# A change to a kernel

A Trainium2 kernel in Tile. Each change is traced through the code before it is run; then its result is given, and at the end why.

## The inputs

From the reference program:

~~~python
D_MODEL = 2048
BATCH = 1
SEQ = 256
DEPTH = 2
N_HEADS = 16
HEAD_DIM = D_MODEL // N_HEADS
D_FF = 4 * D_MODEL
N_META = 16
BLOCK = 128
N_A_LAYERS = DEPTH // 2
N_B_LAYERS = DEPTH - N_A_LAYERS
RMS_EPS = 1e-6
FGATE_BIAS_LO = 1.0
FGATE_BIAS_HI = 6.0
kernel_name = "yoco_fox_stickbreak_hybrid"
_drawn_inputs = setup_inputs
def setup_inputs(seed: int = 0) -> dict:
    key = jax.random.key(seed)
    ks = jax.random.split(key, 16)
    f32 = jnp.float32
    d_in_scale = D_MODEL ** -0.5
    x = jax.random.normal(ks[0], (BATCH, SEQ, D_MODEL), f32)
    meta_tokens = jax.random.normal(ks[1], (N_META, D_MODEL), f32)
    norm_attn = 1.0 + 0.02 * jax.random.normal(ks[2], (DEPTH, D_MODEL), f32)
    norm_mlp = 1.0 + 0.02 * jax.random.normal(ks[3], (DEPTH, D_MODEL), f32)
    w_up = jax.random.normal(ks[4], (DEPTH, D_MODEL, D_FF), f32) * d_in_scale
    w_down = jax.random.normal(ks[5], (DEPTH, D_FF, D_MODEL), f32) * (D_FF ** -0.5)
    fox_w_in = jax.random.normal(ks[6], (N_A_LAYERS, D_MODEL, 3 * D_MODEL + N_HEADS), f32) * d_in_scale
    fox_b_f = (jnp.linspace(FGATE_BIAS_LO, FGATE_BIAS_HI, N_HEADS, dtype=f32)[None, :]
               + 0.1 * jax.random.normal(ks[7], (N_A_LAYERS, N_HEADS), f32))
    fox_w_o = jax.random.normal(ks[8], (N_A_LAYERS, D_MODEL, D_MODEL), f32) * d_in_scale
    kv_norm = 1.0 + 0.02 * jax.random.normal(ks[9], (D_MODEL,), f32)
    w_kv = jax.random.normal(ks[10], (D_MODEL, 2 * D_MODEL), f32) * d_in_scale
    sb_w_q = jax.random.normal(ks[11], (N_B_LAYERS, D_MODEL, D_MODEL), f32) * d_in_scale
    sb_w_o = jax.random.normal(ks[12], (N_B_LAYERS, D_MODEL, D_MODEL), f32) * d_in_scale
    final_norm = 1.0 + 0.02 * jax.random.normal(ks[13], (D_MODEL,), f32)
    return {"x": x, "meta_tokens": meta_tokens, "norm_attn": norm_attn, "norm_mlp": norm_mlp,
            "w_up": w_up, "w_down": w_down, "fox_w_in": fox_w_in, "fox_b_f": fox_b_f,
            "fox_w_o": fox_w_o, "kv_norm": kv_norm, "w_kv": w_kv, "sb_w_q": sb_w_q,
            "sb_w_o": sb_w_o, "final_norm": final_norm}
def setup_inputs(seed=0):
    import zlib
    import numpy as np
    out = dict(_drawn_inputs(seed))
    spreads = {}
    factors = {'norm_attn': 4.969, 'kv_norm': 6.2, 'final_norm': 7.708, 'norm_mlp': 3.262}
    for name, (base, spread) in spreads.items():
        noise = np.random.default_rng([zlib.crc32(name.encode()), seed]).standard_normal(out[name].shape)
        drawn = base * np.exp(spread * noise) if base else spread * noise
        out[name] = __import__('jax').numpy.asarray(drawn.astype(out[name].dtype))
    for name, factor in factors.items():
        out[name] = (out[name] * factor).astype(out[name].dtype)
    return out
~~~

## The kernel

This version passes the check below. Lines that stand in the diff are not repeated here, as marked.

~~~python
import math
from contextlib import ExitStack
import concourse.bass as bass
import concourse.tile as tile
from concourse import mybir
from concourse._compat import with_exitstack
from concourse.masks import make_identity
F32 = mybir.dt.float32
F32R = mybir.dt.float32r
BF16 = mybir.dt.bfloat16
AF = mybir.ActivationFunctionType
ALU = mybir.AluOpType
AX = mybir.AxisListType
P = 128
D = 2048
NC = D // P
M = 16
S = 256
T = M + S
EPS = 1e-6
BIG = 1.0e30
QSCALE = 1.0 / math.sqrt(P)
N_FF = 4
G_A0, G_M0, G_KV, G_A1, G_M1, G_FIN = range(6)
@with_exitstack
def yoco_kernel(ctx: ExitStack, tc: tile.TileContext, hT_in, gains, b_f, w_f, w_qkv0, w_o0, w_up, w_dn,
                w_kv, w_q1, w_o1, outT):
    nc = tc.nc
    const = ctx.enter_context(tc.tile_pool(name="const", bufs=1))
    wraw = ctx.enter_context(tc.tile_pool(name="wraw", bufs=3))
    wspl = ctx.enter_context(tc.tile_pool(name="wspl", bufs=3))
    xs = ctx.enter_context(tc.tile_pool(name="xs", bufs=2))
    tmp = ctx.enter_context(tc.tile_pool(name="tmp", bufs=2))
    att = ctx.enter_context(tc.tile_pool(name="att", bufs=2))
    pacc = ctx.enter_context(tc.tile_pool(name="pacc", bufs=4, space=bass.MemoryType.PSUM))
    patt = ctx.enter_context(tc.tile_pool(name="patt", bufs=4, space=bass.MemoryType.PSUM))
    nc.scalar.preload_act_table_set("natural_log_exp_and_others")
# ... lines 38 to 79 stand in the diff
        return hi, lo
    def split_chunk(sp, gi, c, t0):
        hi, lo = sp
        g = g_sb[:, gi, c:c + 1]
        nc.scalar.activation(hi[:, c, t0:], hT[:, c, t0:], AF.Copy, scale=g)
        nc.vector.scalar_tensor_tensor(out=lo[:, c, t0:], in0=hT[:, c, t0:], scalar=g,
                                       in1=hi[:, c, t0:].bitcast(F32), op0=ALU.mult, op1=ALU.subtract)
    class Norm:
        def __init__(self, label, t0):
            self.label, self.t0 = label, t0
            self.acc = tmp.tile([P, T], F32, tag="ssq", bufs=1, name=f"ssq_{label}")
        def add(self, c):
            t0 = self.t0
            if c == 0:
                nc.scalar.activation(self.acc[:, t0:], hT[:, c, t0:], AF.Square)
                return
            sq = tmp.tile([P, T], F32, tag="sq", name=f"sq_{self.label}_{c}")
            nc.scalar.activation(sq[:, t0:], hT[:, c, t0:], AF.Square)
            nc.vector.tensor_tensor(out=self.acc[:, t0:], in0=self.acc[:, t0:], in1=sq[:, t0:], op=ALU.add)
        def finish(self):
            n = T - self.t0
            ps = patt.tile([P, 512], F32, tag="patt", name=f"pms_{self.label}")
            nc.tensor.matmul(ps[:, :n], mean_w, self.acc[:, self.t0:], start=True, stop=True)
            a = tmp.tile([P, T], F32, tag="rs_a", bufs=1, name=f"rs_a_{self.label}")
            y = tmp.tile([P, T], F32, tag="rs_y", bufs=1, name=f"rs_y_{self.label}")
            t = tmp.tile([P, T], F32, tag="rs_t", bufs=1, name=f"rs_t_{self.label}")
            r = tmp.tile([P, T], F32, tag="rstd", name=f"rstd_{self.label}")
            nc.vector.tensor_scalar(a[:, :n], ps[:, :n], EPS, None, op0=ALU.add)
            nc.scalar.activation(y[:, :n], a[:, :n], AF.Ln)
            nc.scalar.activation(y[:, :n], y[:, :n], AF.Exp, scale=-0.5)
            nc.vector.tensor_tensor(out=t[:, :n], in0=y[:, :n], in1=y[:, :n], op=ALU.mult)
            nc.vector.tensor_tensor(out=t[:, :n], in0=t[:, :n], in1=a[:, :n], op=ALU.mult)
            nc.vector.tensor_scalar(t[:, :n], t[:, :n], -0.5, 1.5, op0=ALU.mult, op1=ALU.add)
# ... lines 113 to 119 stand in the diff
        accs = [pacc.tile([P, 512], F32, tag="acc", name=f"acc_{u}_{m}") for m in range(4)]
# ... lines 121 to 127 stand in the diff
                wlo = wspl.tile([P, 2, 512], F32R, tag="wlo", name=f"wlo_{u}_{kb}_{hf}")
                src = raw[:, 2 * hf:2 * hf + 2, :]
                nc.scalar.activation(whi, src, AF.Copy)
                nc.vector.tensor_tensor(out=wlo, in0=src, in1=whi.bitcast(F32), op=ALU.subtract)
                parts.append((whi, wlo))
            order = [(kc, m) for kc in range(4) for m in range(4)]
            if kb == 3:
                order = [(kc, m) for m in range(4) for kc in range(4)]
            for kc, m in order:
                whi, wlo = parts[kc // 2]
                k = 4 * kb + kc
                wh = whi[:, kc % 2, m * P:(m + 1) * P]
                wl = wlo[:, kc % 2, m * P:(m + 1) * P]
                first = kb == 0 and kc == 0
                last = kb == 3 and kc == 3
                nc.tensor.matmul(accs[m][:, :n], wh, hi[:, k, t0:], start=first, stop=False)
                nc.tensor.matmul(accs[m][:, :n], wh, lo[:, k, t0:], start=False, stop=False)
                nc.tensor.matmul(accs[m][:, :n], wl, hi[:, k, t0:], start=False, stop=last)
                if last:
                    evac(m, accs[m][:, :n])
    def residual_add(c, acc, t0):
# ... lines 149 to 182 stand in the diff
        nc.gpsimd.memset(f_k, -1.0)
# ... lines 184 to 260 stand in the diff
        for g in range(4):
            def evac(m, acc, g=g):
                c = 4 * g + m
                residual_add(c, acc, t0)
# ... lines 265 to 272 stand in the diff
                def evac(m, acc, g=g):
# ... lines 274 to 357 stand in the diff
            ob = wraw.tile([P, 4, 512], F32, tag="raw", name=f"ob_{c}")
        nc.vector.scalar_tensor_tensor(out=ob[:, c % 4, :S], in0=hT[:, c, M:], scalar=g_sb[:, G_FIN, c:c + 1],
                                       in1=rstd[:, M:], op0=ALU.mult, op1=ALU.mult)
        if c % 4 == 3:
            nc.sync.dma_start(outT[:, c - 3:c + 1, :], ob[:, :, :S])
def _blocks(w):
    import numpy as np
    n = w.shape[1] // 512
    b = w.reshape(4, 4, P, n, 512).transpose(3, 0, 2, 1, 4)
    return np.ascontiguousarray(b).reshape(n, 4, P, 2048)
def _feature_major(a):
    return a.T.reshape(NC, P, a.shape[0]).transpose(1, 0, 2)
def kernel(x, meta_tokens, norm_attn, norm_mlp, w_up, w_down, fox_w_in, fox_b_f, fox_w_o, kv_norm, w_kv,
           sb_w_q, sb_w_o, final_norm):
    import numpy as np
    import concourse.bacc as bacc
    from concourse.bass_utils import run_bass_kernel_spmd
    f = np.asarray
    x, meta_tokens, norm_attn, norm_mlp = f(x), f(meta_tokens), f(norm_attn), f(norm_mlp)
    w_up, w_down, fox_w_in, w_kv = f(w_up), f(w_down), f(fox_w_in), f(w_kv)
    gains = np.stack([norm_attn[0], norm_mlp[0], f(kv_norm), norm_attn[1], norm_mlp[1], f(final_norm)])
    qkv = _blocks(fox_w_in[0][:, :3 * D]).reshape(3, 4, 4, P, 2048)
    kv = _blocks(w_kv).reshape(2, 4, 4, P, 2048)
    arrays = {
        "hT_in": _feature_major(np.concatenate([meta_tokens, x[0]], axis=0)),
        "gains": gains.reshape(6, NC, P).transpose(2, 0, 1),
        "b_f": f(fox_b_f).reshape(NC, 1),
        "w_f": fox_w_in[0][:, 3 * D:].reshape(NC, P, NC).transpose(1, 0, 2),
        "w_qkv0": qkv.transpose(1, 0, 2, 3, 4).reshape(12, 4, P, 2048),
        "w_o0": _blocks(f(fox_w_o)[0]),
        "w_up": np.stack([_blocks(w).reshape(4, 4, 4, P, 2048) for w in w_up]),
        "w_dn": np.stack([[_blocks(w[i * D:(i + 1) * D]) for i in range(N_FF)] for w in w_down]),
        "w_kv": kv.transpose(1, 0, 2, 3, 4).reshape(8, 4, P, 2048),
        "w_q1": _blocks(f(sb_w_q)[0]),
        "w_o1": _blocks(f(sb_w_o)[0]),
    }
    arrays = {k: np.ascontiguousarray(v) for k, v in arrays.items()}
    nc = bacc.Bacc("TRN2", target_bir_lowering=False, num_devices=1)
# ... lines 396 to 402 stand in the diff
    return np.ascontiguousarray(got.transpose(2, 1, 0).reshape(1, S, D))
~~~

## The check

Each version is built for the chip and then run in the instruction-level simulator with its race detector on. The run must end, and the outputs must be finite and agree with the reference within bounds. A version can fail by a data race, a semaphore race, a deadlock, NaN or inf, wrong values, a read of memory that it has not written, or a refusal by the build. The simulator fills memory that was never written with NaN and refuses most reads of bytes that still belong to an earlier tile. Tile gives a tile its slot at its first write; tiles of one tag take their slots in the order in which the code first writes them, while other ready work may be reordered; a deadlock over slots is found when the kernel is built.

## Change 1, to the kernel above

~~~diff
--- before.py
+++ after.py
@@ -38,42 +38,46 @@
     hT = const.tile([P, NC, T], F32, name="hT")
     g_sb = const.tile([P, 6, NC], F32, name="g_sb")
     nc.scalar.dma_start(g_sb, gains)
-    for c in range(0, NC, 4):
-        nc.scalar.dma_start(hT[:, c:c + 4, :], hT_in[:, c:c + 4, :])
     bf_sb = const.tile([NC, 1], F32, name="bf_sb")
-    nc.scalar.dma_start(bf_sb, b_f)
     wf_sb = const.tile([P, NC, NC], F32, name="wf_sb")
-    nc.scalar.dma_start(wf_sb, w_f)
     ident = const.tile([P, P], F32, name="ident")
     make_identity(nc, ident)
     mean_w = const.tile([P, P], F32, name="mean_w")
     nc.vector.memset(mean_w, 1.0 / D)
     nones = const.tile([P, P], F32, name="nones")
     nc.vector.memset(nones, -1.0)
+    nones_r = const.tile([P, P], F32R, name="nones_r")
+    nc.vector.tensor_copy(nones_r, nones)
     ntri = const.tile([P, P], F32, name="ntri")
     nc.gpsimd.memset(ntri, -1.0)
     nc.gpsimd.affine_select(out=ntri, in_=ntri, compare_op=ALU.is_ge, fill=0.0, base=0,
                             pattern=[[-1, P]], channel_multiplier=1)
+    ntri_r = const.tile([P, P], F32R, name="ntri_r")
+    nc.vector.tensor_copy(ntri_r, ntri)
     maskA = const.tile([P, 416], F32, name="maskA")
     nc.gpsimd.memset(maskA, 0.0)
     nc.gpsimd.affine_select(out=maskA[:, 0:144], in_=maskA[:, 0:144], compare_op=ALU.is_ge, fill=BIG,
                             base=M, pattern=[[-1, 144]], channel_multiplier=1)
     nc.gpsimd.affine_select(out=maskA[:, 144:416], in_=maskA[:, 144:416], compare_op=ALU.is_ge, fill=BIG,
                             base=M + P, pattern=[[-1, T]], channel_multiplier=1)
-    maskM = const.tile([M, 4, M], F32, name="maskM")
+    maskM = const.tile([64, 4, 32], F32, name="maskM")
     nc.gpsimd.memset(maskM, 0.0)
     nc.gpsimd.affine_select(out=maskM, in_=maskM, compare_op=ALU.is_ge, fill=BIG, base=0,
-                            pattern=[[0, 4], [-1, M]], channel_multiplier=1)
-    maskB = const.tile([P, 416], F32, name="maskB")
+                            pattern=[[-M, 4], [-1, 32]], channel_multiplier=1)
+    nc.gpsimd.affine_select(out=maskM, in_=maskM, compare_op=ALU.is_ge, fill=BIG, base=M - 1,
+                            pattern=[[M, 4], [0, 32]], channel_multiplier=-1)
+    maskB = const.tile([P, 400], F32, name="maskB")
     nc.gpsimd.memset(maskB, 0.0)
     nc.gpsimd.affine_select(out=maskB[:, 0:256], in_=maskB[:, 0:256], compare_op=ALU.is_gt, fill=-BIG,
                             base=M, pattern=[[1, 256]], channel_multiplier=-1)
     nc.gpsimd.affine_select(out=maskB[:, 256:400], in_=maskB[:, 256:400], compare_op=ALU.is_gt, fill=-BIG,
                             base=0, pattern=[[1, 144]], channel_multiplier=-1)
-    nc.gpsimd.affine_select(out=maskB[:, 400:416], in_=maskB[:, 400:416], compare_op=ALU.is_gt, fill=-BIG,
-                            base=112, pattern=[[1, 16]], channel_multiplier=-1)
-    nc.gpsimd.affine_select(out=maskB[:, 400:416], in_=maskB[:, 400:416], compare_op=ALU.is_ge, fill=-BIG,
-                            base=-112, pattern=[[0, 16]], channel_multiplier=1)
+    maskC = const.tile([64, 4, M], F32, name="maskC")
+    nc.gpsimd.memset(maskC, 0.0)
+    nc.gpsimd.affine_select(out=maskC, in_=maskC, compare_op=ALU.is_gt, fill=-BIG, base=0,
+                            pattern=[[M, 4], [1, M]], channel_multiplier=-1)
+    nc.gpsimd.affine_select(out=maskC, in_=maskC, compare_op=ALU.is_ge, fill=-BIG, base=0,
+                            pattern=[[-M, 4], [0, M]], channel_multiplier=1)
     def new_split(label):
         hi = xs.tile([P, NC, T], F32R, tag="xhi", name=f"xhi_{label}")
         lo = xs.tile([P, NC, T], F32R, tag="xlo", name=f"xlo_{label}")
@@ -113,7 +117,7 @@
             nc.vector.tensor_tensor(out=r[:, self.t0:], in0=y[:, :n], in1=t[:, :n], op=ALU.mult)
             return r
     uid = [0]
-    def gemm_group(wblk, sp, t0, evac):
+    def gemm_group(wblk, sp, t0, evac, before={}, fine=False):
         hi, lo = sp
         uid[0] += 1
         u = uid[0]
@@ -121,7 +125,14 @@
         n = T - t0
         for kb in range(4):
             raw = wraw.tile([P, 4, 512], F32, tag="raw", name=f"raw_{u}_{kb}")
-            nc.sync.dma_start(raw, wblk[kb].rearrange("p (k c) -> p k c", k=4))
+            src_w = wblk[kb].rearrange("p (k c) -> p k c", k=4)
+            if kb in before:
+                before[kb]()
+            if fine and kb == 0:
+                nc.sync.dma_start(raw[:, 0:2], src_w[:, 0:2])
+                nc.sync.dma_start(raw[:, 2:4], src_w[:, 2:4])
+            else:
+                nc.sync.dma_start(raw, src_w)
             parts = []
             for hf in range(2):
                 whi = wspl.tile([P, 2, 512], F32R, tag="whi", name=f"whi_{u}_{kb}_{hf}")
@@ -149,34 +160,80 @@
         nc.vector.tensor_tensor(out=hT[:, c, t0:], in0=acc, in1=hT[:, c, t0:], op=ALU.add)
     norm = Norm("a0", 0)
     xa = new_split("a0")
-    for c in range(NC):
-        split_chunk(xa, G_A0, c, 0)
-        norm.add(c)
-    rstd = norm.finish()
-    nc.gpsimd.tensor_tensor(out=wf_sb, in0=wf_sb, in1=g_sb[:, G_A0, :].unsqueeze(2).to_broadcast([P, NC, NC]),
-                            op=ALU.mult)
-    pf = patt.tile([P, 512], F32, tag="patt", name="pf")
-    for k in range(NC):
-        nc.tensor.matmul(pf[:NC, :T], wf_sb[:, k, :], hT[:, k, :], start=k == 0, stop=k == NC - 1)
-    fx = const.tile([NC, T], F32, name="fx")
-    fe = const.tile([NC, T], F32, name="fe")
-    fc = const.tile([NC, T], F32, name="fc")
-    nc.vector.tensor_tensor(out=fx, in0=pf[:NC, :T], in1=rstd[:NC, :], op=ALU.mult)
-    nc.vector.tensor_scalar(fx, fx, bf_sb, None, op0=ALU.add)
-    nc.scalar.activation(fe, fx, AF.Abs)
-    nc.scalar.activation(fe, fe, AF.Exp, scale=-1.0)
-    nc.scalar.activation(fe, fe, AF.Ln, bias=1.0)
-    nc.vector.scalar_tensor_tensor(out=fx, in0=fx, scalar=0.0, in1=fe, op0=ALU.min, op1=ALU.subtract)
-    nc.vector.memset(fe, 0.0)
-    nc.vector.tensor_tensor_scan(out=fc, data0=fx, data1=fe, initial=0.0, op0=ALU.add, op1=ALU.add)
+    box = {}
+    def load_x(c0, n):
+        nc.sync.dma_start(hT[:, c0:c0 + n, :], hT_in[:, c0:c0 + n, :])
+    def split_x(kb):
+        for c in range(4 * kb, 4 * kb + 4):
+            split_chunk(xa, G_A0, c, 0)
+        for c in range(4 * kb, 4 * kb + 4):
+            norm.add(c)
+    def first_q(kb):
+        if kb == 0:
+            load_x(0, 2)
+            load_x(2, 2)
+        else:
+            load_x(4 * kb, 4)
+        split_x(kb)
+        if kb == 3:
+            box["rstd"] = norm.finish()
     fparts = const.tile([NC, 3, T], BF16, name="fparts")
-    nc.vector.tensor_copy(fparts[:, 0, :], fc)
-    nc.vector.tensor_tensor(out=fx, in0=fc, in1=fparts[:, 0, :], op=ALU.subtract)
-    nc.vector.tensor_copy(fparts[:, 1, :], fx)
-    nc.vector.tensor_tensor(out=fx, in0=fx, in1=fparts[:, 1, :], op=ALU.subtract)
-    nc.vector.tensor_copy(fparts[:, 2, :], fx)
+    def forget_gates(rstd):
+        nc.scalar.dma_start(bf_sb, b_f)
+        nc.scalar.dma_start(wf_sb, w_f)
+        nc.gpsimd.tensor_tensor(out=wf_sb, in0=wf_sb, in1=g_sb[:, G_A0, :].unsqueeze(2).to_broadcast([P, NC, NC]),
+                                op=ALU.mult)
+        pf = patt.tile([P, 512], F32, tag="patt", name="pf")
+        for k in range(NC):
+            nc.tensor.matmul(pf[:NC, :T], wf_sb[:, k, :], hT[:, k, :], start=k == 0, stop=k == NC - 1)
+        fx = tmp.tile([P, T], F32, tag="relu", name="fx")[:NC]
+        fe = tmp.tile([P, T], F32, tag="u2", name="fe")[:NC]
+        fc = tmp.tile([P, T], F32, tag="relu", name="fc")[:NC]
+        nc.vector.tensor_tensor(out=fx, in0=pf[:NC, :T], in1=rstd[:NC, :], op=ALU.mult)
+        nc.vector.tensor_scalar(fx, fx, bf_sb, None, op0=ALU.add)
+        nc.scalar.activation(fe, fx, AF.Abs)
+        nc.scalar.activation(fe, fe, AF.Exp, scale=-1.0)
+        nc.scalar.activation(fe, fe, AF.Ln, bias=1.0)
+        nc.vector.scalar_tensor_tensor(out=fx, in0=fx, scalar=0.0, in1=fe, op0=ALU.min, op1=ALU.subtract)
+        nc.vector.memset(fe, 0.0)
+        nc.vector.tensor_tensor_scan(out=fc, data0=fx, data1=fe, initial=0.0, op0=ALU.add, op1=ALU.add)
+        nc.vector.tensor_copy(fparts[:, 0, :], fc)
+        nc.vector.tensor_tensor(out=fx, in0=fc, in1=fparts[:, 0, :], op=ALU.subtract)
+        nc.vector.tensor_copy(fparts[:, 1, :], fx)
+        nc.vector.tensor_tensor(out=fx, in0=fx, in1=fparts[:, 1, :], op=ALU.subtract)
+        nc.vector.tensor_copy(fparts[:, 2, :], fx)
+    def token_major(vT, pr, t0, label):
+        pv = patt.tile([P, 2, 2, P], F32, tag="patt", name=f"pv_{label}")
+        for i in range(2):
+            for b in range(2):
+                nc.tensor.transpose(pv[:, i, b, :], vT[:, 2 * pr + i, t0 + b * P:t0 + b * P + P], ident)
+        v_sb = att.tile([P, 2, 2, P], F32, tag="v_sb", name=f"v_sb_{label}")
+        nc.scalar.copy(v_sb, pv)
+        return v_sb
+    def packed(src, label):
+        n = src.shape[2]
+        t = att.tile([P, P], F32, tag="pk", name=f"pk_{label}")[:, :4 * n]
+        nc.gpsimd.tensor_copy(t.rearrange("p (h t) -> p h t", h=4), src)
+        return t
+    def put_split(sp, h, nh, t, n, src):
+        nc.scalar.activation(sp[0][:, h:h + nh, t:t + n], src, AF.Copy)
+        nc.vector.tensor_tensor(out=sp[1][:, h:h + nh, t:t + n], in0=src,
+                                in1=sp[0][:, h:h + nh, t:t + n].bitcast(F32), op=ALU.subtract)
     ao = new_split("o0")
     for g in range(4):
+        qT = att.tile([P, 4, T], F32, tag="qT", bufs=4, name=f"qT0_{g}")
+        kT = att.tile([P, 4, T], F32, tag="kT", bufs=1, name=f"kT0_{g}")
+        vT = att.tile([P, 4, T], F32, tag="vT", bufs=1, name=f"vT0_{g}")
+        def evac_q(m, acc, qT=qT):
+            nc.vector.scalar_tensor_tensor(out=qT[:, m, :], in0=acc, scalar=-QSCALE, in1=box["rstd"],
+                                           op0=ALU.mult, op1=ALU.mult)
+        def evac_kv(m, acc, t):
+            nc.vector.tensor_tensor(out=t[:, m, :], in0=acc, in1=box["rstd"], op=ALU.mult)
+        if g == 0:
+            gemm_group(w_qkv0[0], xa, 0, evac_q, {kb: (lambda kb=kb: first_q(kb)) for kb in range(4)}, True)
+            forget_gates(box["rstd"])
+        else:
+            gemm_group(w_qkv0[3 * g], xa, 0, evac_q)
         fg = att.tile([6, 2, 4, T], BF16, tag="qT", bufs=4, name=f"fg_{g}")
         f_q, f_k = fg[:, 0], fg[:, 1]
         nc.gpsimd.memset(f_q, 1.0)
@@ -184,77 +241,71 @@
         for i in range(3):
             nc.scalar.dma_start(f_k[i:i + 1, :, :], fparts[4 * g:4 * g + 4, i, :])
             nc.scalar.dma_start(f_q[3 + i:4 + i, :, :], fparts[4 * g:4 * g + 4, i, :])
-        qT = att.tile([P, 4, T], F32, tag="qT", bufs=4, name=f"qT0_{g}")
-        kT = att.tile([P, 4, T], F32, tag="kT", name=f"kT0_{g}")
-        vT = att.tile([P, 4, T], F32, tag="vT", bufs=1, name=f"vT0_{g}")
-        def evac_q(m, acc, qT=qT):
-            nc.vector.scalar_tensor_tensor(out=qT[:, m, :], in0=acc, scalar=-QSCALE, in1=rstd,
-                                           op0=ALU.mult, op1=ALU.mult)
-        def evac_kv(m, acc, t):
-            nc.vector.tensor_tensor(out=t[:, m, :], in0=acc, in1=rstd, op=ALU.mult)
-        gemm_group(w_qkv0[3 * g], xa, 0, evac_q)
         gemm_group(w_qkv0[3 * g + 1], xa, 0, lambda m, acc: evac_kv(m, acc, kT))
-        gemm_group(w_qkv0[3 * g + 2], xa, 0, lambda m, acc: evac_kv(m, acc, vT))
-        ps0 = patt.tile([P, 512], F32, tag="patt", name=f"ps0_{g}")
+        s = att.tile([P, 4, 416], F32, tag="s", bufs=1, name=f"s_{g}")
         for j in range(4):
             h = 4 * g + j
-            o = ps0[:M, j * M:(j + 1) * M]
-            nc.tensor.matmul(o, qT[:, j, :M], kT[:, j, :M], start=True, stop=False)
-            nc.tensor.matmul(o, f_q[:, j, :M], f_k[:, j, :M], start=False, stop=True)
-        s0 = att.tile([M, 4, M], F32, tag="s0", name=f"s0_{g}")
-        m0 = att.tile([M, 4], F32, tag="m0", name=f"m0_{g}")
-        nc.vector.tensor_tensor(out=s0, in0=ps0[:M, :4 * M].rearrange("p (h k) -> p h k", h=4), in1=maskM,
-                                op=ALU.add)
-        nc.vector.tensor_reduce(out=m0, in_=s0, op=ALU.min, axis=AX.X)
-        nc.vector.tensor_tensor(out=s0, in0=s0, in1=m0.unsqueeze(2).to_broadcast([M, 4, M]), op=ALU.subtract)
-        nc.scalar.activation(s0, s0, AF.Exp, scale=-1.0)
-        nc.vector.tensor_reduce(out=m0, in_=s0, op=ALU.add, axis=AX.X)
-        nc.vector.reciprocal(m0, m0)
-        nc.vector.tensor_tensor(out=s0, in0=s0, in1=m0.unsqueeze(2).to_broadcast([M, 4, M]), op=ALU.mult)
-        for j in range(4):
-            h = 4 * g + j
-            pv = patt.tile([P, 512], F32, tag="patt", name=f"pv0_{h}")
-            nc.tensor.transpose(pv[:, 0:P], vT[:, j, M:M + P], ident)
-            nc.tensor.transpose(pv[:, P:2 * P], vT[:, j, M + P:T], ident)
-            nc.tensor.transpose(pv[:M, 2 * P:3 * P], vT[:, j, 0:M], ident)
-            v_sb = att.tile([P, 3 * P], F32, tag="v_sb", name=f"v_sb0_{h}")
-            vm_sb = att.tile([M, P], F32, tag="vm_sb", name=f"vm_sb0_{h}")
-            nc.scalar.copy(v_sb[:, :2 * P], pv[:, :2 * P])
-            nc.scalar.copy(vm_sb, pv[:M, 2 * P:3 * P])
             ps = patt.tile([P, 512], F32, tag="patt", name=f"ps_{h}")
             for q0, o, n in ((M, 0, 144), (M + P, 144, T)):
                 nc.tensor.matmul(ps[:, o:o + n], qT[:, j, q0:q0 + P], kT[:, j, :n], start=True, stop=False)
                 nc.tensor.matmul(ps[:, o:o + n], f_q[:, j, q0:q0 + P], f_k[:, j, :n], start=False, stop=True)
-            s = att.tile([P, 416], F32, tag="s", name=f"s_{h}")
             st = att.tile([P, 4], F32, tag="st", name=f"st_{h}")
             for i, (o, n) in enumerate(((0, 144), (144, T))):
-                nc.vector.tensor_tensor_reduce(out=s[:, o:o + n], in0=ps[:, o:o + n], in1=maskA[:, o:o + n],
+                nc.vector.tensor_tensor_reduce(out=s[:, j, o:o + n], in0=ps[:, o:o + n], in1=maskA[:, o:o + n],
                                                scale=1.0, scalar=3.0e38, op0=ALU.add, op1=ALU.min,
                                                accum_out=st[:, i:i + 1])
-                nc.scalar.activation(s[:, o:o + n], s[:, o:o + n], AF.Exp, bias=st[:, i:i + 1], scale=-1.0,
+                nc.scalar.activation(s[:, j, o:o + n], s[:, j, o:o + n], AF.Exp, bias=st[:, i:i + 1], scale=-1.0,
                                      accum_out=st[:, 2 + i:3 + i])
             nc.vector.reciprocal(st[:, 2:4], st[:, 2:4])
             for i, (o, n) in enumerate(((0, 144), (144, T))):
-                nc.vector.tensor_scalar(s[:, o:o + n], s[:, o:o + n], st[:, 2 + i:3 + i], None, op0=ALU.mult)
-            pm = patt.tile([P, 512], F32, tag="patt", name=f"pm_{h}")
-            nc.tensor.transpose(pm[:M, 0:M], s0[:, j, :], ident[:M, :M])
-            nc.tensor.transpose(pm[:M, M:M + P], s[:, 0:M], ident)
-            nc.tensor.transpose(pm[:M, M + P:T], s[:, 144:144 + M], ident)
-            pp = patt.tile([P, 512], F32, tag="patt", name=f"pp_{h}")
-            nc.tensor.transpose(pp[:, 0:P], s[:, M:144], ident)
-            nc.tensor.transpose(pp[:, P:2 * P], s[:, 144 + M:144 + M + P], ident)
-            nc.tensor.transpose(pp[:, 2 * P:3 * P], s[:, 144 + M + P:416], ident)
-            pm_sb = att.tile([M, T], F32, tag="pm_sb", name=f"pm_sb_{h}")
-            pp_sb = att.tile([P, 416], F32, tag="pp_sb", name=f"pp_sb_{h}")
-            nc.scalar.copy(pm_sb, pm[:M, :T])
-            nc.vector.tensor_copy(pp_sb[:, :3 * P], pp[:, :3 * P])
-            po = patt.tile([P, 512], F32, tag="patt", name=f"po0_{h}")
-            nc.tensor.matmul(po[:, :T], vm_sb, pm_sb, start=True, stop=False)
-            nc.tensor.matmul(po[:, M:T], v_sb[:, 0:P], pp_sb[:, 0:2 * P], start=False, stop=False)
-            nc.tensor.matmul(po[:, M + P:T], v_sb[:, P:2 * P], pp_sb[:, 2 * P:3 * P], start=False, stop=True)
-            nc.scalar.activation(ao[0][:, h, :], po[:, :T], AF.Copy)
-            nc.vector.tensor_tensor(out=ao[1][:, h, :], in0=po[:, :T], in1=ao[0][:, h, :].bitcast(F32),
-                                    op=ALU.subtract)
+                nc.vector.tensor_scalar(s[:, j, o:o + n], s[:, j, o:o + n], st[:, 2 + i:3 + i], None, op0=ALU.mult)
+        ps = patt.tile([P, 512], F32, tag="patt", name=f"ps0_{g}")
+        fm = att.tile([6, 4, M], BF16, tag="fm", bufs=1, name=f"fm_{g}")
+        nc.gpsimd.tensor_copy(fm, f_q[:, :, :M])
+        nc.tensor.matmul(ps[:64, :P], packed(qT[:, :, :M], f"qm_{g}"), kT[:, :, :32], start=True, stop=False)
+        nc.tensor.matmul(ps[:64, :P], fm.rearrange("p h t -> p (h t)"), f_k[:, :, :32], start=False, stop=True)
+        s0 = att.tile([64, P], F32, tag="s0", name=f"s0_{g}")
+        st = att.tile([P, 4], F32, tag="st", name=f"st0_{g}")
+        nc.vector.tensor_tensor_reduce(out=s0, in0=ps[:64, :P], in1=maskM.rearrange("p h k -> p (h k)"), scale=1.0,
+                                       scalar=3.0e38, op0=ALU.add, op1=ALU.min, accum_out=st[:64, 0:1])
+        nc.scalar.activation(s0, s0, AF.Exp, bias=st[:64, 0:1], scale=-1.0, accum_out=st[:64, 1:2])
+        nc.vector.reciprocal(st[:64, 1:2], st[:64, 1:2])
+        nc.vector.tensor_scalar(s0, s0, st[:64, 1:2], None, op0=ALU.mult)
+        pps = []
+        for pr in range(2):
+            pp_sb = att.tile([P, 2, 416], F32, tag="pp", bufs=3, name=f"pp_sb_{g}_{pr}")
+            for i in range(2):
+                j = 2 * pr + i
+                pp = patt.tile([P, 512], F32, tag="patt", name=f"pp_{4 * g + j}")
+                nc.tensor.transpose(pp[:, 0:P], s[:, j, M:144], ident)
+                nc.tensor.transpose(pp[:, P:2 * P], s[:, j, 144 + M:144 + M + P], ident)
+                nc.tensor.transpose(pp[:, 2 * P:3 * P], s[:, j, 144 + M + P:416], ident)
+                nc.vector.tensor_copy(pp_sb[:, i, :3 * P], pp[:, :3 * P])
+            pps.append(pp_sb)
+        pm = patt.tile([P, 512], F32, tag="patt", name=f"pm_{g}")
+        nc.tensor.transpose(pm[:, 0:P], packed(s[:, :, 0:32], f"sm0_{g}"), ident)
+        nc.tensor.transpose(pm[:, P:2 * P], packed(s[:, :, 144:176], f"sm1_{g}"), ident)
+        nc.tensor.transpose(pm[:, 2 * P:2 * P + 64], s0, ident[:64, :64])
+        pm_sb = att.tile([P, 320], F32, tag="pm_sb", bufs=1, name=f"pm_sb_{g}")
+        nc.scalar.copy(pm_sb, pm[:, :320])
+        gemm_group(w_qkv0[3 * g + 2], xa, 0, lambda m, acc: evac_kv(m, acc, vT))
+        pv = patt.tile([P, 512], F32, tag="patt", name=f"pvm_{g}")
+        nc.tensor.transpose(pv[:, :P], packed(vT[:, :, 0:32], f"vm_{g}"), ident)
+        vm_sb = att.tile([P, P], F32, tag="vm_sb", bufs=1, name=f"vm_sb_{g}")
+        nc.scalar.copy(vm_sb, pv[:, :P])
+        po = patt.tile([P, 512], F32, tag="patt", name=f"pom_{g}")
+        nc.tensor.matmul(po[:, :64], vm_sb, pm_sb[:, 256:320], start=True, stop=True)
+        put_split(ao, 4 * g, 4, 0, M, po[:, :64].rearrange("p (h q) -> p h q", h=4))
+        for pr in range(2):
+            v_sb = token_major(vT, pr, M, f"0_{g}_{pr}")
+            po = patt.tile([P, 2, 256], F32, tag="patt", name=f"po0_{g}_{pr}")
+            for i in range(2):
+                j = 2 * pr + i
+                nc.tensor.matmul(po[:, i, :], vm_sb[32 * j:32 * j + M], pm_sb[32 * j:32 * j + M, :256],
+                                 start=True, stop=False)
+                nc.tensor.matmul(po[:, i, :], v_sb[:, i, 0, :], pps[pr][:, i, 0:2 * P], start=False, stop=False)
+                nc.tensor.matmul(po[:, i, P:], v_sb[:, i, 1, :], pps[pr][:, i, 2 * P:3 * P], start=False, stop=True)
+            put_split(ao, 4 * g + 2 * pr, 2, M, S, po)
     def out_proj(w, ao, t0, gi, label):
         norm = Norm(label, t0)
         xm = new_split(label)
@@ -265,8 +316,11 @@
                 split_chunk(xm, gi, c, t0)
                 norm.add(c)
             gemm_group(w[g], ao, t0, evac)
-        return xm, norm.finish()
-    def mlp(layer, xm, rstd, t0, last_evac):
+        return xm, norm
+    def mlp(layer, xm, norm, t0, last_evac):
+        box = {}
+        def get_rstd():
+            box["r"] = norm.finish()
         for f in range(N_FF):
             u = new_split(f"u{layer}_{f}")
             for g in range(4):
@@ -274,84 +328,119 @@
                     c = 4 * g + m
                     r = tmp.tile([P, T], F32, tag="relu", name=f"relu_{layer}_{f}_{c}")
                     u2 = tmp.tile([P, T], F32, tag="u2", name=f"u2_{layer}_{f}_{c}")
-                    nc.vector.scalar_tensor_tensor(out=r[:, t0:], in0=acc, scalar=0.0, in1=rstd[:, t0:],
+                    nc.vector.scalar_tensor_tensor(out=r[:, t0:], in0=acc, scalar=0.0, in1=box["r"][:, t0:],
                                                    op0=ALU.max, op1=ALU.mult)
                     nc.scalar.activation(u2[:, t0:], r[:, t0:], AF.Square)
                     nc.scalar.activation(u[0][:, c, t0:], u2[:, t0:], AF.Copy)
                     nc.vector.tensor_tensor(out=u[1][:, c, t0:], in0=u2[:, t0:],
                                             in1=u[0][:, c, t0:].bitcast(F32), op=ALU.subtract)
-                gemm_group(w_up[layer, f, g], xm, t0, evac)
+                gemm_group(w_up[layer, f, g], xm, t0, evac, {3: get_rstd} if f == g == 0 else {})
             for g in range(4):
                 def evac(m, acc, g=g):
                     residual_add(4 * g + m, acc, t0)
                     if f == N_FF - 1:
                         last_evac(4 * g + m)
                 gemm_group(w_dn[layer, f, g], u, t0, evac)
-    xm, rstd_m = out_proj(w_o0, ao, 0, G_M0, "m0")
+    xm, norm_m = out_proj(w_o0, ao, 0, G_M0, "m0")
     norm1 = Norm("a1", 0)
-    box = {}
     def after_layer0(c):
         if c == 0:
             box["xq"] = new_split("a1")
         split_chunk(box["xq"], G_A1, c, M)
         norm1.add(c)
-    mlp(0, xm, rstd_m, 0, after_layer0)
+    mlp(0, xm, norm_m, 0, after_layer0)
     xq = box["xq"]
     xc = new_split("kv")
-    for c in range(NC):
-        split_chunk(xc, G_KV, c, 0)
-    rstd = norm1.finish()
+    def get_rstd1():
+        box["rstd"] = norm1.finish()
     qT1 = [att.tile([P, 4, T], F32, tag="qT", bufs=4, name=f"qT1_{g}") for g in range(4)]
     for g in range(4):
         def evac_q1(m, acc, g=g):
-            nc.vector.scalar_tensor_tensor(out=qT1[g][:, m, :S], in0=acc, scalar=QSCALE, in1=rstd[:, M:],
+            nc.vector.scalar_tensor_tensor(out=qT1[g][:, m, :S], in0=acc, scalar=QSCALE, in1=box["rstd"][:, M:],
                                            op0=ALU.mult, op1=ALU.mult)
-        gemm_group(w_q1[g], xq, M, evac_q1)
+        def before(kb, g=g):
+            if g == 0 and kb == 3:
+                get_rstd1()
+            if g > 0:
+                for c in range(4 * kb + g - 1, min(4 * kb + g, NC)):
+                    split_chunk(xc, G_KV, c, 0)
+                if g == 3:
+                    split_chunk(xc, G_KV, 4 * kb + 3, 0)
+        gemm_group(w_q1[g], xq, M, evac_q1, {kb: (lambda kb=kb: before(kb)) for kb in range(4)})
     ao = new_split("o1")
     for g in range(4):
-        kT = att.tile([P, 4, T], F32, tag="kT", name=f"kT1_{g}")
+        kT = att.tile([P, 4, T], F32, tag="kT", bufs=1, name=f"kT1_{g}")
         vT = att.tile([P, 4, T], F32, tag="vT", bufs=1, name=f"vT1_{g}")
         gemm_group(w_kv[2 * g], xc, 0, lambda m, acc: evac_kv(m, acc, kT))
-        gemm_group(w_kv[2 * g + 1], xc, 0, lambda m, acc: evac_kv(m, acc, vT))
-        for j in range(4):
-            h = 4 * g + j
-            q = qT1[g][:, j, :S]
-            pv = patt.tile([P, 512], F32, tag="patt", name=f"pv1_{h}")
-            for i, t0 in enumerate((0, P, T - P)):
-                nc.tensor.transpose(pv[:, i * P:(i + 1) * P], vT[:, j, t0:t0 + P], ident)
-            v_sb = att.tile([P, 3 * P], F32, tag="v_sb", name=f"v_sb1_{h}")
-            nc.scalar.copy(v_sb, pv[:, :3 * P])
-            pz = patt.tile([P, 512], F32, tag="patt", name=f"pz_{h}")
-            nc.tensor.matmul(pz[:, 0:256], kT[:, j, 0:P], q, start=True, stop=True)
-            nc.tensor.matmul(pz[:, 256:400], kT[:, j, P:2 * P], q[:, 112:256], start=True, stop=True)
-            nc.tensor.matmul(pz[:, 400:416], kT[:, j, T - P:T], q[:, 240:256], start=True, stop=True)
-            z = att.tile([P, 416], F32, tag="s", name=f"z_{h}")
-            e = att.tile([P, 416], F32, tag="pp_sb", name=f"e_{h}")
-            nc.vector.tensor_tensor(out=z, in0=pz[:, :416], in1=maskB, op=ALU.add)
+        q = qT1[g]
+        def softplus(e, z):
             nc.scalar.activation(e, z, AF.Abs)
             nc.scalar.activation(e, e, AF.Exp, scale=-1.0)
             nc.scalar.activation(e, e, AF.Ln, bias=1.0)
             nc.vector.scalar_tensor_tensor(out=e, in0=z, scalar=0.0, in1=e, op0=ALU.max, op1=ALU.add)
-            pt = patt.tile([P, 512], F32, tag="patt", name=f"pt_{h}")
-            nc.tensor.matmul(pt[:, 0:256], ntri, e[:, 0:256], start=True, stop=False)
-            nc.tensor.matmul(pt[:, 112:256], nones, e[:, 256:400], start=False, stop=False)
-            nc.tensor.matmul(pt[:, 240:256], nones, e[:, 400:416], start=False, stop=True)
-            nc.tensor.matmul(pt[:, 256:400], ntri, e[:, 256:400], start=True, stop=False)
-            nc.tensor.matmul(pt[:, 384:400], nones, e[:, 400:416], start=False, stop=True)
-            nc.tensor.matmul(pt[:, 400:416], ntri, e[:, 400:416], start=True, stop=True)
-            a = z
-            nc.vector.tensor_tensor(out=a, in0=pt[:, :416], in1=z, op=ALU.add)
-            nc.scalar.activation(a, a, AF.Exp)
-            po = patt.tile([P, 512], F32, tag="patt", name=f"po1_{h}")
-            nc.tensor.matmul(po[:, 0:256], v_sb[:, 0:P], a[:, 0:256], start=True, stop=False)
-            nc.tensor.matmul(po[:, 112:256], v_sb[:, P:2 * P], a[:, 256:400], start=False, stop=False)
-            nc.tensor.matmul(po[:, 240:256], v_sb[:, 2 * P:3 * P], a[:, 400:416], start=False, stop=True)
-            nc.scalar.activation(ao[0][:, h, M:], po[:, :S], AF.Copy)
-            nc.vector.tensor_tensor(out=ao[1][:, h, M:], in0=po[:, :S], in1=ao[0][:, h, M:].bitcast(F32),
-                                    op=ALU.subtract)
-    xm, rstd_m = out_proj(w_o1, ao, M, G_M1, "m1")
+        pz = patt.tile([P, 512], F32, tag="patt", name=f"pzc_{g}")
+        nc.tensor.matmul(pz[:64, :64], packed(kT[:, :, 256:T], f"kc_{g}"), q[:, :, 240:S], start=True, stop=True)
+        zc = att.tile([64, 64], F32, tag="s0", name=f"zc_{g}")
+        ec = att.tile([64, 64], F32, tag="ec", name=f"ec_{g}")
+        nc.vector.tensor_tensor(out=zc, in0=pz[:64, :64], in1=maskC.rearrange("p h q -> p (h q)"), op=ALU.add)
+        softplus(ec, zc)
+        pt = patt.tile([P, 512], F32, tag="patt", name=f"ptc_{g}")
+        nc.tensor.matmul(pt[:64, :64], ntri[:64, :64], ec, start=True, stop=True)
+        nc.tensor.matmul(pt[:, 64:128], nones[:64, :], ec, start=True, stop=True)
+        nc.vector.tensor_tensor(out=zc, in0=pt[:64, :64], in1=zc, op=ALU.add)
+        nc.scalar.activation(zc, zc, AF.Exp)
+        sc = att.tile([P, 4, M], F32, tag="sc", name=f"sc_{g}")
+        nc.vector.tensor_copy(sc, pt[:, 64:128].rearrange("p (h q) -> p h q", h=4))
+        z = att.tile([P, 4, 416], F32, tag="s", bufs=1, name=f"z_{g}")
+        for pr in range(2):
+            zp = z[:, 2 * pr:2 * pr + 2, :400]
+            pa = patt.tile([P, 2, 256], F32, tag="patt", name=f"pza_{g}_{pr}")
+            pb = patt.tile([P, 2, 256], F32, tag="patt", name=f"pzb_{g}_{pr}")
+            for i in range(2):
+                j = 2 * pr + i
+                nc.tensor.matmul(pa[:, i, :], kT[:, j, 0:P], q[:, j, :S], start=True, stop=True)
+                nc.tensor.matmul(pb[:, i, :144], kT[:, j, P:2 * P], q[:, j, 112:S], start=True, stop=True)
+            nc.vector.tensor_tensor(out=zp[:, :, 0:256], in0=pa, op=ALU.add,
+                                    in1=maskB[:, 0:256].unsqueeze(1).to_broadcast([P, 2, 256]))
+            nc.vector.tensor_tensor(out=zp[:, :, 256:400], in0=pb[:, :, :144], op=ALU.add,
+                                    in1=maskB[:, 256:400].unsqueeze(1).to_broadcast([P, 2, 144]))
+            e = att.tile([P, 2, 416], F32, tag="pp", bufs=3, name=f"e_{g}_{pr}")[:, :, :400]
+            e_hi = att.tile([P, 2, 416], F32R, tag="pp", bufs=3, name=f"eh_{g}_{pr}")[:, :, :400]
+            e_lo = att.tile([P, 2, 416], F32R, tag="pp", bufs=3, name=f"el_{g}_{pr}")[:, :, :400]
+            softplus(e, zp)
+            nc.scalar.activation(e_hi, e, AF.Copy)
+            nc.vector.tensor_tensor(out=e_lo, in0=e, in1=e_hi.bitcast(F32), op=ALU.subtract)
+            pa = patt.tile([P, 2, 256], F32, tag="patt", name=f"pta_{g}_{pr}")
+            pb = patt.tile([P, 2, 256], F32, tag="patt", name=f"ptb_{g}_{pr}")
+            nc.tensor.matmul(pa, ntri_r, e_hi[:, :, 0:256], start=True, stop=False)
+            nc.tensor.matmul(pa, ntri_r, e_lo[:, :, 0:256], start=False, stop=False)
+            nc.tensor.matmul(pa[:, :, 112:], nones_r, e_hi[:, :, 256:400], start=False, stop=False)
+            nc.tensor.matmul(pa[:, :, 112:], nones_r, e_lo[:, :, 256:400], start=False, stop=True)
+            nc.tensor.matmul(pb[:, :, :144], ntri_r, e_hi[:, :, 256:400], start=True, stop=False)
+            nc.tensor.matmul(pb[:, :, :144], ntri_r, e_lo[:, :, 256:400], start=False, stop=True)
+            for t in (240, 384):
+                nc.vector.tensor_tensor(out=zp[:, :, t:t + M], in0=zp[:, :, t:t + M],
+                                        in1=sc[:, 2 * pr:2 * pr + 2, :], op=ALU.add)
+            nc.vector.tensor_tensor(out=zp[:, :, 0:256], in0=pa, in1=zp[:, :, 0:256], op=ALU.add)
+            nc.vector.tensor_tensor(out=zp[:, :, 256:400], in0=pb[:, :, :144], in1=zp[:, :, 256:400], op=ALU.add)
+            nc.scalar.activation(zp, zp, AF.Exp)
+        gemm_group(w_kv[2 * g + 1], xc, 0, lambda m, acc: evac_kv(m, acc, vT))
+        pv = patt.tile([P, 512], F32, tag="patt", name=f"pvc_{g}")
+        nc.tensor.transpose(pv[:64, :P], packed(vT[:, :, 256:T], f"vc_{g}"), ident)
+        vc_sb = att.tile([64, P], F32, tag="vm_sb", bufs=1, name=f"vc_sb_{g}")
+        nc.scalar.copy(vc_sb, pv[:64, :P])
+        for pr in range(2):
+            v_sb = token_major(vT, pr, 0, f"1_{g}_{pr}")
+            po = patt.tile([P, 2, 256], F32, tag="patt", name=f"po1_{g}_{pr}")
+            for i in range(2):
+                j = 2 * pr + i
+                nc.tensor.matmul(po[:, i, :], v_sb[:, i, 0, :], z[:, j, 0:256], start=True, stop=False)
+                nc.tensor.matmul(po[:, i, 112:], v_sb[:, i, 1, :], z[:, j, 256:400], start=False, stop=False)
+            nc.tensor.matmul(po[:, :, 240:], vc_sb, zc[:, 32 * pr:32 * pr + 32], start=False, stop=True)
+            put_split(ao, 4 * g + 2 * pr, 2, M, S, po)
+    xm, norm_m = out_proj(w_o1, ao, M, G_M1, "m1")
     normf = Norm("fin", M)
-    mlp(1, xm, rstd_m, M, normf.add)
+    mlp(1, xm, norm_m, M, normf.add)
     rstd = normf.finish()
     for c in range(NC):
         if c % 4 == 0:
@@ -396,7 +485,7 @@
     args = [nc.dram_tensor(k, v.shape, mybir.dt.from_np(v.dtype), kind="ExternalInput").ap()
             for k, v in arrays.items()]
     out = nc.dram_tensor("outT", (P, NC, S), F32, kind="ExternalOutput").ap()
-    with tile.TileContext(nc) as tc:
+    with tile.TileContext(nc, schedule_with_timeline_sim=True) as tc:
         yoco_kernel(tc, *args, out)
     r = run_bass_kernel_spmd(nc, [arrays], core_ids=[0])
     got = r.results[0]["outT"]
~~~

### Trace

1. The hunks, in order.
- Constants: input loads leave the head; new `nones_r`, `ntri_r` (F32R), `maskM` [64,4,32], `maskB` [P,400], `maskC` [64,4,16].
- `gemm_group`: `before` hooks, split first `raw` DMA.
- Layer 0 head: `hT` loads, `split_chunk` and `norm.finish` move into hooks; `fx`, `fc` use tag "relu", `fe` "u2"; new tags "pk", "v_sb"; `kT` bufs=1.
- Layer 0 attention: `s` [P,4,416], packed meta block, tag "pp" bufs=3, `po` [P,2,256], operands from partition `32 * j`.
- `out_proj`, `mlp`: `finish` deferred to `box["r"]`.
- Layer 1: `xc` split in hooks; `zc`, `ec`, `sc`, `e_hi`, `e_lo`; `po` shared by two heads.
- Launch: `schedule_with_timeline_sim=True`.

2. Is each moved value written before its first read? `first_q(kb)` loads and splits chunks 4kb..4kb+3 ahead of the matmuls with `k = 4 * kb + kc`. `box["rstd"]` is set in the hook at kb=3, and `evac` is called only at `last`, later in that trip. `get_rstd` and `get_rstd1` sit at kb=3 too. The `box` inside `mlp` is local; `after_layer0` and `evac_kv` use the outer one, which holds the layer-1 value after `get_rstd1`. For `xc`: g=1 writes chunks 0,4,8,12; g=2 writes 1,5,9,13; g=3 writes 2,3 up to 14,15. All 16 precede `w_kv`. `forget_gates` loads `bf_sb` and `wf_sb` itself, and `fg` is filled after it.

3. Can a tag run out of slots? "relu" has 2 slots for `fx` and `fc`. "pp" has 3: two `pp_sb` live in layer 0; `e`, `e_hi`, `e_lo` in layer 1, whose last readers are the `pa`/`pb` matmuls of the same `pr`. "qT" holds `qT0_g` and `fg_g`, later four `qT1`. "xhi"/"xlo": `xc` takes the slot of the last `u`, which is finished; `ao` of layer 1 follows `xq`, released after `w_q1`. "ssq" bufs=1: `ssq_m0` is read at f=0, `ssq_a1` first written at f=3. "patt": `pa` and `pb` for scores are read into `zp` before the second pair needs anything from them. No cycle forms.

4. SBUF bytes per partition. const: 17408+384+32+1024+6×512+1664+512+1600+256+1632 = 27584. wraw 24576, wspl 24576, xs 69632, tmp 12×1088 = 13056. att: qT 17408, kT 4352, vT 4352, s 6656, st 64, fm 128, s0 1024, pp 9984, pk 1024, pm_sb 1280, vm_sb 512, v_sb 4096, ec 512, sc 512 = 51904. Total 211328. The Trainium skill's page "SBUF — State Buffer" gives about 208 KiB usable, so about 1,500 bytes remain. The body of `make_identity` is left out. PSUM stays at 4+4 banks, each new tile being 2048 bytes.

5. The masks. `maskM`: partition p = 16h+q; kept where p−16h'−k ≥ 0 and 15+16h'−p ≥ 0. For h'>h the first fails, for h'<h the second fails, for h'=h it keeps k ≤ q. So `s0` is zero off the own head and for keys 16..31, and the 128-row product into `pom` is exact. `maskC`: p = 16h+k, kept where 16h'+i−p > 0 and p−16h' ≥ 0, which is h'=h and i>k, the strict causal rule for tokens 256+i and 256+k. Masked entries give softplus 0 and exp 0, all finite. `sc` is added at 240 and at 256+(240−112) = 384, the columns of the same 16 queries.

6. Operands. `packed` and `fm` run on GpSimd with SBUF tiles only. Every Vector instruction added takes one PSUM input. `vm_sb[32 * j:32 * j + M]` and `pm_sb[...]` start together at 0, 32, 64, 96, the positions that the page "TensorE: Matmul & The Clock Gate" of the Trainium skill lists. Do two row tiles meet in one bank? In `po0_g_pr` the tiles for i=0 and i=1 share a bank, but two 128-row matmuls, which use the rows of both, stand between them, and matmuls start and end in program order. Whether the race detector accepts that, the Trainium skill does not say; it stays a possible fault only.

7. Accumulation in layer 0. i=0: start on columns 0:256, add on 0:256, add on 128:256 with stop. Then i=1 starts on 256:512 and clears the bank's bits, but nothing writes 0:256 again, so the data of head 2pr stands. In layer 1, `pa` starts over all 512 columns at once, and `pb[:, :, :144]` starts over both heads in one instruction; their later matmuls find set bits. `pt` has two single matmuls.

8. Accumulation in `po1_g_pr`, one bank, 128 partitions. For g=0, pr=0:
- `matmul(po[:, 0, :], ..., start=True)` clears the bits, sets 0:256.
- `matmul(po[:, 0, 112:], ..., start=False)` adds on 112:256.
- `matmul(po[:, 1, :], ..., start=True)`: by the Trainium skill's page "PSUM — Partial Sum Buffer", this clears the bits of the whole bank on the quadrants written, here all four. Only 256:512 are set again.
- `matmul(po[:, 1, 112:], ...)` adds on 368:512.
- `matmul(po[:, :, 240:], vc_sb, zc[:, 0:32], start=False, stop=True)` addresses 240:256 and 496:512.

Are the bits of 240:256 set at the last one? No matmul has written them since the second start. The write there overwrites, while 496:512 accumulates. The passing code had one head per `po` and one start. The pattern repeats for all 8 (g, pr) trips, so heads 0, 2, …, 14 lose the contribution of keys 0..255 for the last 16 queries.

9. Size of the error. For query 240 (token 256), `maskC` keeps no key, since i=0 > k never holds; `zc` is 0 in that column and the head's output becomes 0. For the next few queries a large share of the weight lies on keys below 256 and is lost. `put_split` reads finite numbers from fully written bytes, so neither NaN nor an unwritten read follows. Half of the attention vector of such a token is wrong going into `w_o1`, the MLP and the final norm.

10. Weighing. The space total fits narrowly, the slots close, and the row-tile sharing of step 6 is only possible. By the PSUM page, the overwrite of step 8 happens on every schedule, because it follows from the program order of the matmuls. The run is expected to build and end with finite outputs that differ from the reference in the last token rows.

Verdict before the run: it gives wrong values (chance of passing: 6 in 100).

### Result

The version failed with a data race.

~~~text
PsumBankConflict: PSUM bank conflict (core 0): PE WRITE(po0_0_0_1119) and the earlier PE WRITE(po0_0_0_1119) both use PSUM bank 5, partitions 0-31, and nothing orders them: the earlier instruction is PE instruction #658 and engine PE is only synchronized with PE instructions through #657. PSUM collision: two Tensor Engine matmuls from different row tiles (stationary operands at SBUF partitions 0 and 32, tiling mode 32x128) write the same PSUM bank quadrant (partitions 0-127 and 0-127) without ordering. The PE array runs different row tiles of one tiling mode concurrently; on trn2 this is NRT error 1004 (PSUM_COLLISION) at 4 or more fp32 columns per matmul and silently wrong sums at 1-2 columns.
Prior Instruction I-1120 :  PE Matmult out=[dt.float32@po0_0_0_1119_set:[[512, 128], [1, 256]]] in=[dt.float32@pm_sb_0_860_set:[[320, 16], [1, 256]], dt.float32@vm_sb_0_1106_set:[[128, 16], [1, 128]]] start_tensor_calc=True stop_tensor_calc=False tile_size=(32, 128) tile_position=(0, 0) 
Current Instruction I-1123 :  PE Matmult out=[dt.float32@po0_0_0_1119_set+256:[[512, 128], [1, 256]]] in=[dt.float32@pm_sb_0_860_set+10240:[[320, 16], [1, 256]], dt.float32@vm_sb_0_1106_set+4096:[[128, 16], [1, 128]]] start_tensor_calc=True stop_tensor_calc=False tile_size=(32, 128) tile_position=(32, 0) 
~~~

## Trying a fix

Step 6 left this open; the message settles it. In `po0_0_0`, I-1120 is head j=0, reading `vm_sb` and `pm_sb` from partition 0; I-1123 is j=1, reading them from partition 32 and writing 256 columns further on. These are two 32x128 row tiles writing one bank. To the checker, the two 128-row matmuls between them supply no ordering: PE is synchronized only through #657, and the earlier write is #658. The change set this off by putting both heads into one `po`. A repair needs a PSUM tile per head, since the operands' partitions fix the row tiles. No other printed bank takes two row tiles of one mode. Separately, step 8's overwrite in `po1_g_pr` holds; each head needs its `vc_sb` product before the next start.

~~~diff
--- before.py
+++ after.py
@@ -299,12 +299,12 @@
         for pr in range(2):
             v_sb = token_major(vT, pr, M, f"0_{g}_{pr}")
-            po = patt.tile([P, 2, 256], F32, tag="patt", name=f"po0_{g}_{pr}")
             for i in range(2):
                 j = 2 * pr + i
+                po = patt.tile([P, 2, 256], F32, tag="patt", name=f"po0_{g}_{j}")
                 nc.tensor.matmul(po[:, i, :], vm_sb[32 * j:32 * j + M], pm_sb[32 * j:32 * j + M, :256],
                                  start=True, stop=False)
                 nc.tensor.matmul(po[:, i, :], v_sb[:, i, 0, :], pps[pr][:, i, 0:2 * P], start=False, stop=False)
                 nc.tensor.matmul(po[:, i, P:], v_sb[:, i, 1, :], pps[pr][:, i, 2 * P:3 * P], start=False, stop=True)
-            put_split(ao, 4 * g + 2 * pr, 2, M, S, po)
+                put_split(ao, 4 * g + j, 1, M, S, po[:, i:i + 1, :])
     def out_proj(w, ao, t0, gi, label):
         norm = Norm(label, t0)
@@ -437,5 +437,5 @@
                 nc.tensor.matmul(po[:, i, :], v_sb[:, i, 0, :], z[:, j, 0:256], start=True, stop=False)
                 nc.tensor.matmul(po[:, i, 112:], v_sb[:, i, 1, :], z[:, j, 256:400], start=False, stop=False)
-            nc.tensor.matmul(po[:, :, 240:], vc_sb, zc[:, 32 * pr:32 * pr + 32], start=False, stop=True)
+                nc.tensor.matmul(po[:, i, 240:], vc_sb, zc[:, M * j:M * j + M], start=False, stop=True)
             put_split(ao, 4 * g + 2 * pr, 2, M, S, po)
     xm, norm_m = out_proj(w_o1, ao, M, G_M1, "m1")
~~~

Each layer-0 bank now receives one 32-row tile, and its slot is reused only after `put_split` has read it. Four "patt" slots still hold `pv` and two `po` tiles, and no SBUF is added. In layer 1 each head finishes all three products before the second start clears the bits; `zc` columns 16j to 16j+15 belong to head j. What remains is a later fault that the early stop hid, such as precision. A pass is likely. Chance of passing: 83 in 100.

The patched version passed the check.

The run confirms that the two hunks together pass; the layer-1 hunk was not tested alone, and the patched version was not run on a chip. It cures the collision: heads no longer share a `po0` bank. It gives up the paired `put_split` in layer 0 and the joint `vc_sb` product. "A repair needs a PSUM tile per head" is too strong: full-height operands, zero outside the head's rows, would also do. So is "each head needs its `vc_sb` product before the next start": omitting the second start would keep the bits.

## Why change 1 failed

The rule that decides the case comes from the Trainium skill's page "PSUM — Partial Sum Buffer": different row tiles may not access one bank at the same time, and software must synchronise them. Before the change `vm_sb` started at partition 0 and each head had its own `po`. For step 8's overwrite the same page gives the rule, and one start per bank was the protection. It reports error 1004 on trn2 for such row-tile collisions; this pair was not run on a chip.

The trace in hindsight. Step 6 reached the pair and let it go: "two 128-row matmuls, which use the rows of both, stand between them, and matmuls start and end in program order." It assumed that this keeps the writes apart, but the PSUM page, cited in step 8 only for the written-bits, requires software synchronisation between row tiles. The start partitions and the shared `po` were printed; that the checker counts the full-height matmuls between as no ordering shows only in the message. Step 10 then ranked the pair "only possible" below a layer-1 fault, although `po0_0_0` comes first.

The overwrite of step 8 follows from the PSUM page, but its wrong values were not seen in a run. Step 6 should say at most one PSUM input. Step 3 is wrong about `e`: its last reader is the subtraction into `e_lo`, and the `pa`/`pb` matmuls read only `e_hi` and `e_lo`. Step 1 calls "v_sb" a new tag, but the old code had it in both layers.

To carry over. When a change takes operands of small matmuls from different start partitions, check whether two different row tiles of one tiling mode write the same quadrant of one PSUM bank; with no wait between them, expect the race detector to object even when full-height matmuls stand in between. A race met early in the run ranks above wrong values judged at its end.
